# A change to a kernel

A Trainium2 kernel in raw Bass. Each change is traced through the code before it is run; then its result is given, and at the end why.

## The inputs

From the reference program:

~~~python
D_MODEL = 1024
BATCH = 1
SEQ = 1024
DEPTH = 1
CHUNK = 64
N_MIXERS = 3
N_HEADS = 16
HEAD_DIM = D_MODEL // N_HEADS
Q_BLOCK = 128
SG_CHUNK = 128
SG_WIDTH = D_MODEL
SG_GROUPS = 8
SG_GROUP_DIM = SG_WIDTH // SG_GROUPS
CONV_WIDTH = 31
D_FF = 4 * D_MODEL
N_A = (DEPTH + 2) // N_MIXERS
N_B = (DEPTH + 1) // N_MIXERS
N_C = DEPTH // N_MIXERS
EPS = 1e-6
D_MIX = D_MODEL
D_POOL = D_MIX // 4
POOL_WINDOWS = (2, 4, 8, 16)
N_POOL_GROUPS = len(POOL_WINDOWS)
POOL_GROUP = D_POOL // N_POOL_GROUPS
D_RWKV = D_MIX - D_POOL
HEAD_SIZE = 64
N_RWKV_HEADS = D_RWKV // HEAD_SIZE
D_DECAY_LORA = 64
D_AAA_LORA = 64
D_GATE_LORA = 128
D_RWKV_IN = 3 * D_RWKV + D_DECAY_LORA + D_AAA_LORA + D_GATE_LORA
D_IN = D_POOL + D_RWKV_IN
N_GROUPS = 4
EXPERTS_PER_GROUP = 8
N_EXPERTS = N_GROUPS * EXPERTS_PER_GROUP
TOP_K = 2
D_EXPERT = D_MODEL // 4
ROW_BLOCK = 128
LN_EPS = 1e-5
LNX_EPS = 64e-5
DEEPNORM_ALPHA = (2.0 * DEPTH) ** 0.25
DEEPNORM_BETA = (8.0 * DEPTH) ** -0.25
def setup_inputs(seed=0):
    out = dict(first_inputs(seed))
    for name, value in second_inputs(seed + 1).items():
        if name != "x":
            out[name + "_2"] = value
    return out
def setup_inputs(seed=0):
    import zlib
    import numpy as np
    out = dict(_drawn_inputs(seed))
    spreads = {}
    factors = {'norm_mix': 4.219,
     'fox_q_norm': 5.695,
     'fox_k_norm': 6.257,
     'a0_2': 4.622,
     'k_k_2': 23.644,
     'k_a_2': 3.193,
     'lnx_b_2': 28.92,
     'ln1_b_2': 3.768,
     'router_group_b_2': 4.998,
     'router_expert_b_2': 7.635,
     'ln2_b_2': 5.52,
     'w_up_2': 4.148,
     'lnx_g_2': 3.401}
    for name, (base, spread) in spreads.items():
        noise = np.random.default_rng([zlib.crc32(name.encode()), seed]).standard_normal(out[name].shape)
        drawn = base * np.exp(spread * noise) if base else spread * noise
        out[name] = __import__('jax').numpy.asarray(drawn.astype(out[name].dtype))
    for name, factor in factors.items():
        out[name] = (out[name] * factor).astype(out[name].dtype)
    return out
~~~

## The kernel

This version passes the check below. Parts that the changes do not touch are left out, as marked.

~~~python
from contextlib import ExitStack
import concourse.bass as bass
from concourse import mybir
F32 = mybir.dt.float32
BF16 = mybir.dt.bfloat16
I32 = mybir.dt.int32
U32 = mybir.dt.uint32
ALU = mybir.AluOpType
ACT = mybir.ActivationFunctionType
AX = mybir.AxisListType
P = 128
S = 1024
D = 1024
# ... lines 14 to 16 left out
HEADS = 16
# ... lines 18 to 32 left out
    def ps(self, name, shape, dt=F32):
        return self.stack.enter_context(self.nc.psum_tensor(f"{self.tag}_{name}", shape, dt))
    def sem(self, name):
        handle = self.stack.enter_context(self.nc.semaphore(f"{self.tag}_{name}"))
        USED.append(handle)
        return handle
# ... lines 39 to 80 left out
        last = nc.tensor.matmul(pmod[:, m:m + 1], lhsT=acc[m // KT][:, (m % KT) * P:(m % KT + 1) * P],
                                rhs=ones[:, 0:1], start=True, stop=True)
# ... lines 83 to 106 left out
def stage_norm_qkv(nc, x, cols1, w_ada, w_f, b_f, w_qkv, qk_gain, main, xres, modc, cols, silu, hT, wf, fb, ss, f_rows, gates, norm, gain, ident):
# ... lines 108 to 118 left out
    BLOCKS_OF = {"c11": (0, 0), "c22": (1, 1), "c21": (1, 0), "c12": (0, 1)}
    SQUARES = ("c11", "c22", "c21", "c12")
    with Scope(nc, "qkv") as s:
# ... lines 122 to 124 left out
        ps = s.ps("ps", [P, 8, NB])
# ... lines 126 to 167 left out
        with nc.Block() as block:
# ... lines 169 to 188 left out
            def _(pe):
                def product(c, i, name):
# ... lines 191 to 197 left out
                    t1, t2 = i * P, NB + i * P
# ... lines 199 to 203 left out
                    weights = {"m1": lambda k: hT[:, k, t1:t1 + P], "m2": lambda k: hT[:, HK + k, t1:t1 + P],
                               "m5": lambda k: S1[k][:, i * P:(i + 1) * P], "m6": lambda k: S2[k][:, i * P:(i + 1) * P],
                               "m7": lambda k: hT[:, k, t2:t2 + P], "m4": lambda k: hT[:, HK + k, t2:t2 + P],
# ... lines 207 to 214 left out
                def turn(r):
# ... lines 216 to 246 left out
                for r in range(KT):
                    turn(r)
# ... lines 249 to 251 left out
                for r in range(KT, 2 * KT):
                    turn(r)
# ... lines 254 to 280 left out
            def _(act):
                def squares(c, i, name):
# ... lines 283 to 286 left out
                    t2, n2 = BLOCKS_OF[name]
                    at = c * QN + n2 * HN
                    nc.scalar.activation(sq, main[:, i + 4 * t2, at:at + HN], ACT.Square).then_inc(squared, 1)
# ... lines 290 to 349 left out
            def _(dve):
# ... lines 351 to 370 left out
                def block_of(c, i, name):
                    t2, n2 = BLOCKS_OF[name]
                    at = c * QN + n2 * HN
                    return main[:, i + 4 * t2, at:at + HN]
# ... lines 375 to 377 left out
                def reduce_squares(c, i, name):
                    t2, n2 = BLOCKS_OF[name]
                    dve.wait_ge(squared, square_at(c, i, name))
                    h = (c * QN + n2 * HN) // HD
                    nc.vector.tensor_reduce(ss[:, i + 4 * t2, h:h + HPB], sq.rearrange("p (h d) -> p h d", d=HD),
# ... lines 383 to 549 left out
def stage_attention(nc, x, xres, qkv, norm, gain, tail, f_rows, w_ada, w_o, silu, ada_acc, ident, ident16, future16):
    first = attention_turns()
    with Scope(nc, "att") as s:
# ... lines 553 to 558 left out
        rwide = tail[:, 2 * D:3 * D].rearrange("p (a b c) -> p a b c", a=2, b=4)
        rT = tail[:, 3 * D:3 * D + NB]
        wa = s.sb("wa", [P, 2, D])
        score = s.ps("score", [P, 4, NB])
        turn = s.ps("turn", [P, 2, NB])
# ... lines 564 to 578 left out
        with nc.Block() as block:
# ... lines 580 to 603 left out
            def _(pe):
                def turn_qk(p, r):
# ... lines 606 to 610 left out
                    for j in range(4):
                        last = nc.tensor.transpose(turn[:, 0, j * P:(j + 1) * P], qkv[:, 4 * (r % 2) + j, cols(r // 2, p)], ident[:])
# ... lines 613 to 634 left out
                def turn_p(g, c):
                    i = tile_of(g)
                    for h in range(2):
# ... lines 638 to 641 left out
                        for j in range(4 * c, min(4 * c + 4, i + 1)):
                            last = nc.tensor.transpose(turn[:, h, (j % 4) * P:(j % 4 + 1) * P],
# ... lines 644 to 659 left out
                def turn_r(p, half):
                    pe.wait_ge(spread, 2 * p + half + 1)
                    pe.wait_ge(left[0], first["r", p, half])
                    for n in range(4):
                        last = nc.tensor.transpose(turn[:, 0, n * P:(n + 1) * P], rwide[:, half, n, :], ident[:])
# ... lines 665 to 687 left out
            def _(dve):
# ... lines 689 to 705 left out
                def take_p(g, c):
# ... lines 707 to 710 left out
                    nc.vector.tensor_copy(probT[g % 2][:, 1, c * NB:c * NB + w], turn[:, 1, 0:w]).then_inc(left[1], 1)
# ... lines 712 to 755 left out
            def _(act):
                def take_qk(p, r):
                    act.wait_ge(turned[0], first["qk", p, r] + 1)
                    dst = qkv[:, 4 * (r % 2):4 * (r % 2) + 4, cols(r // 2, p)]
                    src = turn[:, 0, :].rearrange("p (a b) -> p a b", b=P)
# ... lines 761 to 764 left out
                def take_p(g, c):
# ... lines 766 to 769 left out
                    nc.scalar.copy(probT[g % 2][:, 0, c * NB:c * NB + w], turn[:, 0, 0:w]).then_inc(left[0], 1)
                def take_r(p, half):
# ... lines 772 to 774 left out
                    nc.scalar.copy(rT, turn[:, 0, :]).then_inc(left[0], 1)
# ... lines 776 to 803 left out
            def _(pool):
                def stage(p):
                    for w in range(2):
                        heads = slice(w * HEADS + 2 * p, w * HEADS + 2 * p + 2)
                        q = qkv[:, :, cols(w, p)].rearrange("p t (h d) -> p t h d", d=HD)
                        nc.gpsimd.tensor_tensor(q, q, norm[:, :, heads].unsqueeze(3).to_broadcast([P, TT, 2, HD]),
# ... lines 810 to 824 left out
QB = NB // 2
def finish_pass(nc, dve, C, gate, xres, t1, ended, base, copied):
# ... lines 827 to 852 left out
    yield from row(m5, t1 + 1, 1, at22)
# ... lines 854 to 856 left out
    yield from row(m1, t1, 0, at11)
# ... lines 858 to 860 left out
    yield from row(m4, t1 + 1, 0, at21)
# ... lines 862 to 865 left out
    yield from row(m3, t1, 1, at12)
def stage_out_mlp(nc, main, tail, early, w1, w2, w_head, xres, ada_acc, b_ada, cols, modc, gates, ones, ident):
# ... lines 868 to 872 left out
    with Scope(nc, "mlp") as s:
# ... lines 874 to 878 left out
        ps = s.ps("ps", [P, 8, NB])
# ... lines 880 to 888 left out
        T1, T2, T4 = (tail[:, n * D:(n + 1) * D].rearrange("p (k c) -> p k c", k=HK) for n in range(3))
# ... lines 890 to 892 left out
        in_tail = tail.rearrange("p (m c) -> p m c", c=NB)
# ... lines 894 to 906 left out
        out_copy = [in_pair[:, 3, :], tail[:, 2 * D:2 * D + NB]]
# ... lines 908 to 950 left out
        def last_user(place):
            users = []
            for n in range(2 * FPAIRS):
                users += [(n, name) for name in PRODUCTS]
                if 1 <= n <= 4:
                    users += [("turn", 2 * (n - 1)), ("turn", 2 * (n - 1) + 1)]
# ... lines 957 to 974 left out
        with nc.Block() as block:
# ... lines 976 to 1018 left out
            def _(pe):
# ... lines 1020 to 1024 left out
                def out_product(q, name):
# ... lines 1026 to 1028 left out
                    t1, t2 = 2 * q, 2 * q + 1
# ... lines 1030 to 1033 left out
                    rows, cols_of = {"m1": (main[:, t1, 0:NB], WO11), "m2": (main[:, t1, NB:D], WO21), "m5": (OS1, OT1),
                                     "m6": (OS2, OT2), "m7": (main[:, t2, 0:NB], WO12), "m4": (main[:, t2, NB:D], OT4),
                                     "m3": (OS4, WO22)}[name]
                    for k in range(HK):
                        last = nc.tensor.matmul(ps[:, out_bank(q, name), :], lhsT=rows[:, k * P:(k + 1) * P], rhs=cols_of[:, k, :],
                                                start=k == 0, stop=k == HK - 1)
                    last.then_inc(mm, 1)
                def turn_h(half, c):
# ... lines 1042 to 1047 left out
                    else:
                        b = turn_bank(c)
                        read_before(("turn", c))
# ... lines 1051 to 1053 left out
                def read_before(place):
# ... lines 1055 to 1057 left out
                    if user[0] == "turn":
# ... lines 1059 to 1080 left out
                def up_pair(half, j):
                    n = half * FPAIRS + j
                    b1, b2 = half * NB, half * NB + QB
# ... lines 1084 to 1091 left out
                    product(n, j, "m1", raw(0, 0), token(0, b1))
# ... lines 1093 to 1097 left out
                    product(n, j, "m7", sum_of(2), token(0, b2))
                    product(n, j, "m2", raw(0, HK), token(HK, b1))
                    pe.wait_ge(tokens, 4 * half + 4)
                    product(n, j, "m4", raw(1, HK), lambda k: T4[:, k, :])
                    product(n, j, "m3", sum_of(3), token(HK, b2))
                def down_product(g, j, name):
                    t1, t2 = ((2 * (g % 2) + e) * P for e in range(2))
# ... lines 1105 to 1109 left out
                    lhsT, rhs = {"m1": (raw(0, t1), weight(0, 0)), "m2": (raw(1, t1), weight(1, 0)),
                                 "m3": (S[:, 3 * P:4 * P], weight(1, 1)), "m4": (raw(1, t2), T[2]),
# ... lines 1112 to 1240 left out
            def _(dve):
# ... lines 1242 to 1296 left out
                def down_sums(g, j, i, x):
# ... lines 1298 to 1317 left out
                    else:
                        t1, t2 = ((2 * (g % 2) + e) * P for e in range(2))
                        A11, A12, A21, A22 = (hidden(2 * j + f)[:, t:t + P] for f, t in ((0, t1), (1, t1), (0, t2), (1, t2)))
# ... lines 1321 to 1451 left out
HS = 64
# ... lines 1453 to 1456 left out
LEVELS = 6
# ... lines 1458 to 1461 left out
class Steps:
    def __init__(self, sem, names):
        self.sem, self.names = sem, names.split()
    def at(self, i, name):
        return i * len(self.names) + self.names.index(name) + 1
class Early:
    def __init__(self, scope, par_all):
# ... lines 1469 to 1472 left out
        self.cst = scope.sb("cst", [P, 4 + LEVELS + 1, WIN])
        self.head_of = scope.sb("head_of", [P, 2])
        self.keep = scope.sb("keep", [P, 2 * P])
def stage_pool(nc, main, tail, early, head_cols, pool_w, inv_count, lora_in, gate, xres, y_dram, ident, pre, A):
# ... lines 1477 to 1479 left out
    with Scope(nc, "pool") as s:
# ... lines 1481 to 1484 left out
        ps = s.ps("ps", [P, 8, NB])
        ws = early.rearrange("p (n k c) -> p n k c", n=4, k=KT)
        xT = main[:, :, 2 * D:3 * D]
        copies = tail.rearrange("p (m c) -> p m c", c=NB)
# ... lines 1489 to 1498 left out
        with nc.Block() as block:
# ... lines 1500 to 1553 left out
            def _(act):
# ... lines 1555 to 1572 left out
                nc.scalar.activation(lora_in[0:HS, 0, :], lora_in[0:HS, 0, :], ACT.Tanh).then_inc(bent, 1)
# ... lines 1574 to 1582 left out
            def _(dve):
# ... lines 1584 to 1595 left out
                def pool_sums(half, n):
# ... lines 1597 to 1599 left out
                    for level in range(2 + 2 * n):
                        lo = start + (2 * lag - 1) * half
                        last = level == 1 + 2 * n
                        if last:
                            done(nc.vector.tensor_tensor(dst[HS:P, lo:hi], src[HS:P, lo:hi], src[HS:P, lo - lag:hi - lag], ALU.add))
                            done(nc.vector.tensor_copy(dst[0:HS, lo:hi], src[0:HS, lo:hi]))
# ... lines 1606 to 1630 left out
def stage_rwkv(nc, ps, main, tail, early, pre, w_rkv, lora_up, ln_rows, lora_in, w_mix, ident):
# ... lines 1632 to 1636 left out
    TOP = LEVELS - 1
    with Scope(nc, "rwkv") as s:
        ws, up, par_all, gains, cst, head_of, keep = pre.ws, pre.up, pre.par_all, pre.gains, pre.cst, pre.head_of, pre.keep
        xT, mixT = main[:, :, 2 * D:3 * D], main[:, :, 0:D]
        halves = tail[:, 768:768 + UNITS * NPAR]
        rest_ka = tail[:, 1024:1024 + UNITS * NPAR]
        rk_all = tail[:, 1280:1280 + 2 * UNITS].rearrange("p (u h) -> p u h", h=2)
        causal = cst[:, 0:4, :].rearrange("p a b -> p (a b)")
        level = [cst[:, 4 + n, :] for n in range(LEVELS)]
        same_place = cst[:, 4 + LEVELS, :]
# ... lines 1647 to 1656 left out
        bon = s.sb("bon", [P, 2, 2])
        AR = early[:, 12 * UT:16 * UT].rearrange("p (a b c) -> p a b c", a=2, b=2)
        KB = s.sb("KB", [P, 2, 2, P])
        tm = s.sb("tm", [P, 2, 3, P])
        GM = tail[:, 1536:2560].rearrange("p (h w n c) -> p h w n c", h=2, w=2, n=4)
        TI = tail[:, 0:256].rearrange("p (u c) -> p u c", u=4)
        TX = tail[:, 256:512].rearrange("p (u c) -> p u c", u=4)
        XS = tail[:, 512:768].rearrange("p (u c) -> p u c", u=4)
        AW = tail[:, 2560:3072].rearrange("p (u a c) -> p u a c", u=4, a=2)
        GH = tail[:, 3072:3584].rearrange("p (u a c) -> p u a c", u=4, a=2)
        QT = s.sb("QT", [P, NW, WIN])
        ZT = s.sb("ZT", [P, NW, HS])
        ST = s.sb("ST", [P, NW, HS])
        STF = s.sb("STF", [P, HS])
        Y = s.sb("Y", [P, 2, 2, HS])
        YN = s.sb("YN", [P, 2, 2, HS])
        BV = s.sb("BV", [P, 2, 2, HS])
        stats = s.sb("stats", [P, 4, 6])
        mv = s.sb("mv", [P, 4, 2])
        rstd = s.sb("rstd", [P, 3, 4])
        def mixed(u):
            n = min(u, UNITS - 1)
            return mixT[:, 2 + n // WPAIRS, n % WPAIRS * UT:(n % WPAIRS + 1) * UT]
        w_in = [s.sem("w_in_r"), s.sem("w_in_k"), s.sem("w_in_v")]
        mixed_first, rows_in = s.sem("mixed_first"), s.sem("rows_in")
        up_in, cleared, zeroed, mix_in = s.sem("up_in"), s.sem("cleared"), s.sem("zeroed"), s.sem("mix_in")
        pe_l = Steps(s.sem("pe_lora"), "wa")
        pe_a = Steps(s.sem("pe_make"), "g k kk_sum r v gram")
# ... lines 1685 to 1694 stand in the diff
                      "stf0 q st0 stf1 st1 stf2 st2 stf3 st3")
        pool_w = Steps(s.sem("pool_win"), "bv")
        pe_y = Steps(s.sem("pe_norm"), "back")
        act_y = Steps(s.sem("act_norm"), "y_root n0 n1 n2 n3")
        dve_y = Steps(s.sem("dve_norm"), "s0 s1 s2 s3 a0 a1 a2 a3 y_eps y_inv y_nb y_out")
        pool_y = Steps(s.sem("pool_norm"), "y_g y_bv")
        pool_a = Steps(s.sem("pool_make"), "rk")
        def units():
            return [(2 * h + w, w, h) for h in range(2) for w in range(2)]
        def rows(e):
            return slice(e * WIN, (e + 1) * WIN)
        def heads(h):
            return slice(h * HS, (h + 1) * HS)
        def places():
            return [(i, w, h, e) for i, w, h in units() for e in range(HALVES)]
        def crossed():
            return [(2 * h + w, w, h, e, e ^ h) for w in range(2) for h in range(2) for e in range(HALVES)]
        def quarters(w):
            return [(2 * h + w, h, e) for h in range(2) for e in range(HALVES)]
        def wait(eng, steps, unit, name):
            if not (isinstance(unit, int) and unit < 0):
                eng.wait_ge(steps.sem, steps.at(unit, name))
# ... lines 1717 to 1725 left out
        with nc.Block() as block:
# ... lines 1727 to 1743 left out
            def _(pe):
                A_BANK, B_BANK = 6, 7
                def body(q, col, new_pair, prev, win, nxt):
# ... lines 1747 to 1749 left out
                    def decay_and_rate(unit):
# ... lines 1751 to 1754 left out
                        for n in range(2):
                            last = nc.tensor.matmul(ps[:, 4 + n, 0:UT], lhsT=up[heads(n), n, :],
                                                    rhs=lora_in[heads(n), 0, bass.ds(unit % WPAIRS * UT, UT)], start=True, stop=True)
# ... lines 1758 to 1765 left out
                    def project(n, halves):
# ... lines 1767 to 1769 left out
                        if 0 in halves:
# ... lines 1771 to 1774 left out
                            else:
                                wait(pe, act_a, u, "g")
                                if win:
                                    wait(pe, act_w, q, "aw1")
                        for at in halves:
# ... lines 1780 to 1782 left out
                            for m in range(2):
                                last = nc.tensor.matmul(ps[heads(m), banks[half], 0:UT], lhsT=ws[heads(half), n, k, heads(m)],
                                                        rhs=columns(k, heads(half)), start=(k == 0), stop=(k == KT - 1))
                        if 2 * KT - 1 in halves:
                            last.then_inc(pe_a.sem, 1)
                    def gram(w):
                        for n in range(2):
                            at = (2 * w + n) * 2 * WIN
                            for i, h, e in quarters(w):
                                last = nc.tensor.matmul(ps[rows(e), 2 + h, at:at + 2 * WIN].rearrange("p (a b) -> p a b", a=2),
                                                        lhsT=KB[heads(h), w, 1 - n, rows(e)],
                                                        rhs=AR[heads(h), u % 2, :, w * P + e * WIN:w * P + (e + 1) * WIN],
                                                        start=True, stop=True)
                        return last
                    if win:
                        wait(pe, dve_a, q, "R")
                        wait(pe, dve_w, y, "st3")
                        for w in range(2):
                            for n, src in enumerate((AR[:, q % 2, 0, w * P:(w + 1) * P], KB[:, w, 1, :], KB[:, w, 0, :],
                                                     V[:, w * P:(w + 1) * P])):
                                last = nc.tensor.transpose(ps[:, w, n * P:(n + 1) * P], src, ident[:])
                        last.then_inc(pe_w.sem, 1)
                    if nxt:
                        if u < 2:
                            decay_and_rate(u)
                        if new_pair:
                            pe.wait_ge(up_in, 16 * new_pair)
                        wait(pe, act_a, u - 1, "v")
                        wait(pe, act_w, y, "y1")
# ... lines 1812 to 1824 stand in the diff
                                for e in range(HALVES):
                                    last = nc.tensor.matmul(ps[rows(e), h, at + w:at + w + 1],
                                                            lhsT=rows_of[heads(h), w * P + e * WIN:w * P + (e + 1) * WIN],
                                                            rhs=factor[heads(h), h:h + 1], start=True, stop=True)
                        return last
                    def between(l):
                        if l == 1:
                            project(0, range(0, 4))
                        if l == 2:
                            if win:
                                wait(pe, act_w, q, "aw1")
                                wait(pe, pool_a, q, "rk")
                                sums_by_head(0, RK, rk_all[:, q, :]).then_inc(pe_w.sem, 1)
                            if nxt:
                                wait(pe, act_a, u, "kk_sq")
                                sums_by_head(2, SQ, head_of).then_inc(pe_a.sem, 1)
# ... lines 1841 to 1846 left out
                        if l == 5:
                            if prev:
                                if nxt:
                                    wait(pe, dve_a, u, "n2")
                                elif win:
                                    wait(pe, dve_w, q, "bon")
# ... lines 1853 to 1855 left out
                                                               ident[:])
                                last.then_inc(pe_y.sem, 1)
                            project(2, range(11, 13))
                    def behind(l):
                        if l == 1:
                            project(0, range(4, 7))
                        if l == 2:
                            project(0, range(10, 13))
                        if l == 3:
                            project(2, range(1, 4))
                        if l == 4:
                            project(2, range(8, 11))
                    for l in range(1, LEVELS):
                        if win:
                            wait(pe, dve_w, q, f"ti{l - 1}")
                            for i, w, h, e, to in crossed():
# ... lines 1872 to 1877 stand in the diff
                            if l == 1:
                                wait(pe, act_w, q, "tx_1")
                            else:
                                wait(pe, dve_w, q, f"tx{l - 1}")
                            if l == TOP and nxt:
                                wait(pe, dve_a, u, "r_z")
                            for i, w, h, e, at in crossed():
                                if l < TOP:
                                    last = nc.tensor.matmul(ps[rows(e), 2 + h, w * WIN:(w + 1) * WIN], lhsT=TX[rows(at), i, :],
                                                            rhs=XS[rows(at), i, :], start=True, stop=True)
                                else:
                                    last = nc.tensor.matmul(ps[rows(at), 4, i * WIN:(i + 1) * WIN], lhsT=XS[rows(at), i, :],
                                                            rhs=TX[rows(at), i, :], start=True, stop=True)
                            last.then_inc(pe_w.sem, 1)
                        behind(l)
                    project(2, range(13, 16))
                    if not win:
# ... lines 1895 to 1900 left out
                    wait(pe, dve_w, q, f"tx{TOP}")
                    wait(pe, act_w, q, "aw1")
# ... lines 1903 to 1906 left out
                    for tile in range(2):
                        for i, w, h, e, at in crossed():
                            if w == tile:
                                last = nc.tensor.matmul(ps[rows(e), 4 - 2 * w + h, 0:P], lhsT=TX[rows(at), i, :],
                                                        rhs=AW[rows(at), i, :, :].rearrange("p a b -> p (a b)"), start=True, stop=True)
                        last.then_inc(pe_w.sem, 1)
                    def y_out(h, w, e):
                        return ps[rows(e), 6 + h, 0:HS]
                    def e_out(h, w, e):
                        return ps[heads(h), (4 if w == 0 else 0) + e, 0:HS]
                    def y_from_v(w):
                        for i, h, e in quarters(w):
                            nc.tensor.matmul(y_out(h, w, e), lhsT=GM[rows(e), h, w, 3, :], rhs=tm[rows(e), w, 2, heads(h)],
                                             start=True, stop=False)
                    def y_from_h(w):
                        for i, h, e in quarters(w):
                            last = nc.tensor.matmul(y_out(h, w, e), lhsT=GM[rows(e), h, w, 1, :], rhs=GH[rows(e), i, 1, :],
                                                    start=False, stop=False)
                        return last
                    def e_from_v(w):
                        for i, h, e in quarters(w):
                            nc.tensor.matmul(e_out(h, w, e), lhsT=tm[rows(e), w, 1, heads(h)], rhs=tm[rows(e), w, 2, heads(h)],
                                             start=True, stop=False)
                    def e_from_h(w):
                        for i, h, e in quarters(w):
                            last = nc.tensor.matmul(e_out(h, w, e), lhsT=tm[rows(e), w, 0, heads(h)], rhs=GH[rows(e), i, 1, :],
                                                    start=False, stop=False)
                        return last
                    def e_state(n):
                        for h in range(2):
                            last = nc.tensor.matmul(e_out(h, n // HALVES, n % HALVES), lhsT=ZT[heads(h), n, :], rhs=ST[heads(h), n, :],
                                                    start=False, stop=True)
                        last.then_inc(pe_w.sem, 1)
                    def y_state(n):
                        for h in range(2):
                            last = nc.tensor.matmul(y_out(h, n // HALVES, n % HALVES), lhsT=QT[heads(h), n, :], rhs=ST[heads(h), n, :],
# ... lines 1943 to 1946 left out
                    else:
                        wait(pe, act_w, y, "y1")
                    y_from_v(0)
                    wait(pe, act_w, q, "gh0")
                    e_from_v(0)
                    wait(pe, act_w, q, "gh1")
                    for w in range(2):
                        for i, h, e in quarters(w):
                            last = nc.tensor.matmul(ps[heads(h), 2 + e, w * WIN:(w + 1) * WIN], lhsT=GH[rows(e), i, 0, :],
                                                    rhs=GM[rows(e), h, w, 1, :], start=True, stop=True)
                    last.then_inc(pe_w.sem, 1)
                    wait(pe, dve_w, q, "bon")
# ... lines 1959 to 1961 left out
                    for w in range(2):
                        for i, h, e in quarters(w):
                            last = nc.tensor.matmul(ps[heads(h), e, w * HS:(w + 1) * HS], lhsT=GH[rows(e), i, 0, :],
                                                    rhs=tm[rows(e), w, 0, heads(h)], start=True, stop=True)
                    last.then_inc(pe_w.sem, 1)
                    y_from_h(0)
                    e_from_h(0).then_inc(pe_w.sem, 1)
                    wait(pe, act_w, q, "z")
                    wait(pe, dve_w, y, "st3")
                    wait(pe, pe_w, q, "own0")
                    e_state(0)
                    e_from_v(1)
                    e_from_h(1).then_inc(pe_w.sem, 1)
                    wait(pe, dve_w, q, "st0")
                    e_state(1)
                    wait(pe, dve_w, q, "q")
                    y_state(0)
                    y_state(1).then_inc(pe_w.sem, 1)
# ... lines 1980 to 1982 left out
                    wait(pe, dve_w, q, "st1")
                    wait(pe, pe_w, q, "own1")
                    e_state(2)
                    wait(pe, act_w, q, "y0")
                    y_from_v(1)
                    y_from_h(1).then_inc(pe_w.sem, 1)
                    decay_and_rate(u + 1)
                    wait(pe, dve_w, q, "st2")
# ... lines 1991 to 1993 left out
                    wait(pe, pe_w, q, "own2")
                    y_state(2)
                    y_state(3).then_inc(pe_w.sem, 1)
                def mix_first(n):
                    if n == 0:
                        pe.wait_ge(mix_in, 32)
                        wait(pe, act_w, UNITS - 1, "y1")
                        wait(pe, dve_w, UNITS - 1, "st3")
# ... lines 2002 to 2009 left out
            def _(act):
                def body(q, col, new_pair, prev, win, nxt):
# ... lines 2012 to 2019 left out
                    def x_out(l):
                        if win:
                            wait(act, pe_w, q, f"x{l}")
                            if l == 1:
                                wait(act, act_w, q, "tx_1")
                            copy(act_w, XS[:].rearrange("p (h w) t -> p h (w t)", h=2), ps[:, 2:4, 0:2 * WIN])
# ... lines 2026 to 2028 left out
                        for n, (dst, col) in enumerate(((LW, W0), (SA, A0))):
                            nc.scalar.activation(dst[:], ps[:, 4 + n, 0:UT], ACT.Tanh, scale=0.5,
                                                 bias=halves[:, unit * NPAR + col:unit * NPAR + col + 1]).then_inc(act_a.sem, 1)
                    if u < 2:
                        rates(u)
                    if win:
                        wait(act, pe_w, q, "turn")
                        wait(act, pool_w, y, "bv")
                        copy(act_w, tm[:, :, 1:3, :], ps[:, 0:2, 2 * P:4 * P].rearrange("p w (a b) -> p w a b", a=2))
                        copy(act_w, AW[:, 0:2, 0, :], ps[:, 0:2, 0:HS])
                        for e in range(2):
                            copy(act_w, AW[rows(1 - e), 2:4, 0, :], ps[rows(e), 0:2, HS:P])
                        for w in range(2):
                            for h in range(2):
                                nc.scalar.activation(tm[:, w, 0, heads(h)], ps[:, w, P + h * HS:P + (h + 1) * HS], ACT.Identity,
                                                     scale=n2[:, w, h:h + 1]).then_inc(act_w.sem, 1)
# ... lines 2045 to 2050 stand in the diff
                        copy(act_a, mixed(u), ps[:, 7, UT:2 * UT])
                    if win:
# ... lines 2053 to 2059 stand in the diff
                             scale=halves[:, u * NPAR + K_A:u * NPAR + K_A + 1])
                        wait(act, dve_a, u, "k")
                        make(SQ[:], K, ACT.Square, scale=par_all[:, u * NPAR + K_K:u * NPAR + K_K + 1])
                        make(KK[:], K, ACT.Identity, scale=par_all[:, u * NPAR + K_K:u * NPAR + K_K + 1])
                        make(EP[:], LM[:], ACT.Exp)
                        make(EN[:], LM[:], ACT.Exp, scale=-1.0)
                        make(EX[:], EX[:], ACT.Exp)
                    if nxt:
                        make(fac_exp[:], fac_log[:], ACT.Exp)
                    x_out(2)
                    if prev:
                        wait(act, dve_y, y, "y_eps")
                        nc.scalar.activation(rstd[:, 1, :], rstd[:, 0, :], ACT.Sqrt).then_inc(act_y.sem, 1)
                    x_out(3)
                    if nxt:
                        wait(act, pe_a, u, "r")
                        copy(act_a, Z[:, 0, 1:], bank(6))
# ... lines 2077 to 2081 left out
                    x_out(4)
                    x_out(5)
# ... lines 2084 to 2086 left out
                    if win:
                        for w in range(2):
                            wait(act, pe_w, q, f"gh{w}")
                            copy(act_w, GH[:].rearrange("p (h w) a d -> p h w (a d)", w=2)[:, :, w, :],
                                 ps[:, 4 - 2 * w:6 - 2 * w, 0:P])
                        wait(act, pe_w, q, "z")
                        copy(act_w, ZT[:].rearrange("p (w e) d -> p w e d", e=HALVES),
                             ps[:, 0:HALVES, 0:2 * HS].rearrange("p e (w d) -> p w e d", w=2))
                        for w in range(2):
                            wait(act, pe_w, q, ("y_half", "y")[w])
                            copy(act_w, Y[:, w, :, :], ps[:, 6:8, 0:HS])
# ... lines 2098 to 2102 left out
            def _(pool):
                def body(q, col, new_pair, prev, win, nxt):
# ... lines 2105 to 2115 left out
                    if win:
                        wait(pool, dve_w, q, "bon")
                        wait(pool, act_w, q, "b3")
                        tt(BV[:], tm[:, :, 2, :].rearrange("p w (h d) -> p w h d", h=2),
                           bon[:].unsqueeze(3).to_broadcast([P, 2, 2, HS]), ALU.mult).then_inc(pool_w.sem, 1)
# ... lines 2121 to 2125 left out
            def _(dve):
# ... lines 2127 to 2135 left out
                def body(q, col, new_pair, prev, win, nxt):
# ... lines 2137 to 2147 left out
                    def window(need, ins_of, *args, **kw):
                        if win:
                            if need:
                                wait(dve, dve_w, q, need)
                            ins_of(*args, **kw).then_inc(dve_w.sem, 1)
# ... lines 2153 to 2155 left out
                    def t_in(l):
                        if l < TOP:
                            get(pe_w, q, f"t{l}", win)
                            window(None, put, by_head(TI), block_of[l],
                                   ps[:, 2:4, 0:2 * WIN].rearrange("p h (w t) -> p h w t", w=2))
                            window(f"ti{l}", nc.vector.transpose, tail[:, 256:384], tail[:, 0:128])
                            for e in range(2):
                                window(None, nc.vector.transpose, tail[rows(1 - e), 384:512], tail[rows(e), 128:256])
                        else:
                            get(pe_w, q, f"u{l}", win)
                            window(f"tx{l - 1}", put, by_head(TX), block_of[l],
                                   ps[:, 4, 0:4 * WIN].rearrange("p (h w t) -> p h w t", h=2, w=2))
                    def col_of(n, table=par_all):
                        at = min(u, UNITS - 1) * NPAR + n
                        return table[:, at:at + 1]
                    get(pe_a, q, "gram", win)
                    if win:
                        wait(dve, dve_a, q, "n2")
                    for w in range(2):
                        for h in range(2):
                            window(None, stt, out=GM[:, h, w, 0:2, :].rearrange("p a b -> p (a b)"),
                                   in0=ps[:, 2 + h, 4 * w * WIN:(4 * w + 2) * WIN],
                                   scalar=n2[:, w, h:h + 1], in1=causal[:, 0:2 * WIN], op0=ALU.mult, op1=ALU.mult)
                    first = (TX[:, 0:2, :], XS[:, 2:4, :])
                    for h in range(2):
                        window("gb3", tt, first[h], GM[:, h, :, 0, :], level[0].unsqueeze(1).to_broadcast([P, 2, WIN]), ALU.mult)
                    for h in range(2):
                        window(f"ab{h}", tt, first[h], first[h], same_place.unsqueeze(1).to_broadcast([P, 2, WIN]), ALU.add)
                    window(None, tt, GM[:, :, :, 2:4, :].rearrange("p h w a b -> p (h w) (a b)"),
                           ps[:, 2:4, :].rearrange("p h (w a) -> p (h w) a", w=2)[:, :, 2 * WIN:4 * WIN],
                           causal[:, 2 * WIN:4 * WIN].unsqueeze(1).to_broadcast([P, 4, 2 * WIN]), ALU.mult)
                    window("tx0_0", nc.vector.transpose, tail[:, 0:128], tail[:, 256:384])
                    window("tx0", nc.vector.transpose, tail[:, 128:256], tail[:, 640:768])
                    get(act_w, y, "y1", prev)
                    for n in range(4):
                        norm(None, nc.vector.bn_stats, stats[:, n, :], Y[:, n // 2, n % 2, :])
                    for n in range(4):
                        norm("s3" if n == 0 else None, nc.vector.bn_aggr, mv[:, n, :], stats[:, n, :])
                    norm("a3", ts, rstd[:, 0, :], mv[:, :, 1], LNX_EPS, None, ALU.add)
# ... lines 2195 to 2203 stand in the diff
                    if new_pair is not None:
                        wait(dve, dve_a, u - 1, "carry")
                        nc.vector.memset(Z[:, :, 0:1], 0.0).then_inc(zeroed, 1)
                        dve.wait_ge(zeroed, new_pair + 1)
                    get(act_a, u, "k", nxt)
                    make(None, tt, T0[:], Z[:, 1, 0:UT], Z[:, 1, 1:], ALU.subtract)
                    get(pool_a, q, "rk", win and nxt)
                    make("k_d", stt, out=K, in0=T0[:], scalar=col_of(MU_K), in1=Z[:, 1, 1:], op0=ALU.mult, op1=ALU.add)
                    t_in(2)
                    get(act_a, u, "kk", nxt)
                    make(None, tt, K, K, AG[:], ALU.mult)
                    get(pe_w, q, "bonus", win)
                    get(pool_w, y, "bv", win and prev)
                    window(None, copy, bon[:].rearrange("p w h -> p h w"), ps[:, 0:2, 0:2])
                    get(pe_a, u, "kk_sum", nxt)
                    get(act_w, q, "b3", win and nxt)
# ... lines 2220 to 2224 left out
                    t_in(3)
# ... lines 2226 to 2228 left out
                    t_in(4)
# ... lines 2230 to 2237 left out
                    t_in(5)
                    get(act_a, u, "ex", nxt)
                    get(pe_w, q, "turn", win)
# ... lines 2241 to 2243 left out
                    get(dve_a, q, "fac_in", win)
                    window(None, ts, STF[:], ST[:, 0, :], fac_in[:, 0:1], None, ALU.mult)
# ... lines 2246 to 2250 left out
                    get(pe_w, q, "q", win)
                    window(None, tt, QT[:].rearrange("p (w e) t -> p w e t", e=HALVES),
                           ps[:, 2:2 + HALVES, 0:2 * WIN].rearrange("p e (w t) -> p w e t", w=2),
                           AR[:, q % 2, 1, :].rearrange("p (w e t) -> p w e t", w=2, e=HALVES), ALU.add)
                    def state_in(n):
                        get(pe_w, q, f"e{n}", win)
                        window(f"stf{n}", stt, out=ST[:, n + 1, :], in0=ps[:, (4, 0)[n // HALVES] + n % HALVES, 0:HS],
                               scalar=fac_in[:, n:n + 1], in1=STF[:], op0=ALU.mult, op1=ALU.add)
                        if n + 1 < NW - 1:
                            window(f"st{n}", ts, STF[:], ST[:, n + 1, :], fac_in[:, n + 1:n + 2], None, ALU.mult)
# ... lines 2261 to 2264 left out
                    if new_pair is not None or not nxt:
                        window("st2", nc.vector.memset, STF[:], 0.0)
                        get(pe_w, q, "e3", win)
                        window(None, nc.vector.memset, ST[:, 0, :], 0.0)
                    else:
                        window("st2", ts, STF[:], ST[:, NW - 1, :], fac_exp[:, 0:1], None, ALU.mult)
                        get(pe_w, q, "e3", win)
                        window("stf3", stt, out=ST[:, 0, :], in0=ps[:, HALVES - 1, 0:HS], scalar=fac_exp[:, 0:1], in1=STF[:],
# ... lines 2273 to 2321 left out
def stage_mix_route(nc, ps, mixT, ws, rows, hres, h_dram, w_router, b_router, counts_in, tok_of_row, routing, w_gu, w_d, gu, dn,
# ... lines 2323 to 2327 left out
    with Scope(nc, "mixr") as s:
# ... lines 2329 to 2338 left out
        both = s.sb("both", [P, TT, EXPERTS])
# ... lines 2340 to 2353 left out
        with nc.Block() as block:
# ... lines 2355 to 2368 left out
            def _(pe):
# ... lines 2370 to 2374 left out
                def turn(t):
# ... lines 2376 to 2411 left out
                for t in range(1, TT):
# ... lines 2413 to 2416 left out
                    turn(t - 1)
# ... lines 2418 to 2425 left out
                turn(TT - 1)
# ... lines 2427 to 2455 left out
            def _(dve):
# ... lines 2457 to 2463 left out
                def normalise(t):
# ... lines 2465 to 2470 left out
                    layer_norm_steps(nc, dve, h, stats, mv, rows[:, 0, :], rows[:, 1, :], t, done, root_ready, rooted)
# ... lines 2472 to 2537 left out
def stage_experts_combine(nc, h_dram, w_gu, w_d, gu, dn, xg, over, tok_of_row, routing, y_dram, room, rows, diag, hres, dest, wgt, ln_rows,
# ... lines 2539 to 2541 left out
    with Scope(nc, "ex") as s:
# ... lines 2543 to 2558 left out
        ps = s.ps("ps", [P, 2 * RING, NB])
        px, pg, ph, py = (ps[:, 2 * n:2 * n + 2, :] for n in range(4))
# ... lines 2561 to 2582 left out
        with nc.Block() as block:
            @block.sync
            def _(sp):
# ... lines 2586 to 2592 left out
                for n in range(2):
                    sp.dma_start(rows[:, n, :], ln_rows[n].partition_broadcast(P)).then_inc(r_in, 16)
# ... lines 2595 to 2672 left out
            def _(pe):
# ... lines 2674 to 2693 left out
                def p_turn_x(b, n, turn):
                    pe.wait_ge(x_in[n], 16 * turn)
                    pe.wait_ge(pipe.x_taken, b + 1)
                    turn_x(pipe, b, n)
                def p_up(b, n, turn):
                    pe.wait_ge(w_in[n], 32 * turn)
# ... lines 2700 to 2769 left out
            def _(act):
# ... lines 2771 to 2785 left out
                def p_take_y(b, n, turn):
                    act.wait_ge(pipe.downed, b + 3)
                    act.wait_ge(y_out[n % 2], 16 * turn)
# ... lines 2789 to 2826 left out
            def _(dve):
# ... lines 2828 to 2843 left out
                def p_take_y(b, n, turn):
                    dve.wait_ge(pipe.downed, b + 3)
                    dve.wait_ge(y_out[n % 2], 16 * turn)
                    take_y(pipe, b, n)
                def finish(t):
# ... lines 2849 to 2852 left out
                    nc.vector.scalar_tensor_tensor(out=hres[:, t, :], in0=y[:, t % 2, :], scalar=mv[:, t, 3:4], in1=rows[:, 1, :],
# ... lines 2854 to 2943 left out
                for t in range(TT):
# ... lines 2945 to 2953 left out
                    nc.vector.scalar_tensor_tensor(out=y[:, t % 2, :], in0=hres[:, t, :], scalar=mv[:, t, 1:2], in1=rows[:, 0, :],
# ... lines 2955 to 2959 left out
def first_program(nc, A, scope, xres, f_rows, consts):
# ... lines 2961 to 2974 left out
    tail = scope.sb("tail", [P, 7 * NB])
    ada_acc = [gates[:, 0, :], tail[:, 0:D], tail[:, D:2 * D], gates[:, 1, :]]
    stage_attention(nc, A["x"], xres, main, norm, gain, tail, f_rows, A["w_ada"], A["w_o"], silu, ada_acc, ident, ident16, future16)
    early = scope.sb("early", [P, 8 * NB])
    stage_out_mlp(nc, main, tail, early[:], A["w1"], A["w2"], A["w_head"], xres, ada_acc, A["b_ada"], cols, modc, gates, ones, ident)
    return main, tail, early[:], gates, norm[:]
def second_program(nc, A, scope, main, tail, early, gates, norm, xres, h_dram, y_dram, out_rows, consts):
    ident, ones, cumul = consts[:3]
    with Scope(nc, "mixing") as x:
        with Scope(nc, "pre") as p:
            pre = Early(p, norm.rearrange("p t h -> p (t h)")[:, 0:PAIRS * WPAIRS * NPAR])
            stage_pool(nc, main, tail, early, A["head_cols"], A["pool_w"], A["inv_count"], gates, gates[:, 1, :], xres, y_dram, ident, pre, A)
            ps = x.ps("ps", [P, 8, NB])
            stage_rwkv(nc, ps, main, tail, early, pre, A["w_rkv"], A["lora_up"], A["ln1"], gates, A["w_mix"], ident)
# ... lines 2989 to 2998 left out
    diag = tail[:, 0:2 * D].rearrange("p (c t n) -> p c t n", c=2, t=TT)
# ... lines 3000 to 3006 left out
def layouts_second(np, I):
# ... lines 3008 to 3033 left out
    for l in range(LEVELS):
        n = 1 << l
        row, column = (dst, src) if 0 < l < LEVELS - 1 else (src, dst)
        masks.append((row // (2 * n) == column // (2 * n)) & (row // n < column // n))
    cst = np.stack([m.astype(np.float32) for m in masks + [src == dst]], axis=1)
    heads = (a[:, None] // 64 == np.arange(2)[None, :]).astype(np.float32)
    keep = np.broadcast_to((t[:2 * P] % WIN != 0).astype(np.float32), (P, 2 * P))
    return {
        "w_head": chunks(head, P).transpose(1, 0, 2, 3), "head_cols": head_cols, "pool_w": pool_w, "inv_count": inv_count,
        "w_rkv": rkv, "lora_up": up, "unit_cols": unit_cols, "window_consts": cst, "head_consts": heads, "scan_keep": keep, "lnx_g": I["lnx_g_2"][0],
# ... lines 3044 to 3073 left out
def kernel(**inputs):
# ... lines 3075 to 3077 left out
    I = {k: np.asarray(v) for k, v in inputs.items()}
# ... lines 3079 to 3081 left out
    for name, a in L.items():
        a = np.ascontiguousarray(a)
        arrays[f"in_{name}"] = a
        A[name] = nc.dram_tensor(f"in_{name}", a.shape, mybir.dt.from_np(a.dtype), kind="ExternalInput").ap()
    out = nc.dram_tensor("out_0", (1, S, D), F32, kind="ExternalOutput").ap()
    h_rows = nc.dram_tensor("h_rows", (S, D), F32, kind="Internal").ap()
    f_rows = nc.dram_tensor("f_rows", (HEADS, S), F32, kind="Internal").ap()
    y_rows = nc.dram_tensor("y_rows", (ROWS, D), F32, kind="Internal").ap()
    USED.clear()
    with Scope(nc, "all") as g:
        consts = constants(nc, g)
        xres = g.sb("xres", [P, TT, D])
        main, tail, early, gates, norm = first_program(nc, A, g, xres, f_rows, consts)
        clear_semaphores(nc)
        second_program(nc, A, g, main, tail, early, gates, norm, xres, h_rows, y_rows, out.rearrange("b s d -> (b s) d"), consts)
    r = _run(nc, [arrays], core_ids=[0])
    return r.results[0]["out_0"]
~~~

## The check

Each version is built for the chip and then run in the instruction-level simulator with its race detector on. The run must end, and the outputs must be finite and agree with the reference within bounds. A version can fail by a data race, a semaphore race, a deadlock, NaN or inf, wrong values, a read of memory that it has not written, or a refusal by the build. The simulator fills memory that was never written with NaN and refuses most reads of bytes that still belong to an earlier tile.

## Change 1, to the kernel above

~~~diff
--- before.py
+++ after.py
@@ -1685,10 +1685,10 @@
         act_a = Steps(s.sem("act_make"), "w a k g ag kk_sq kk ep en ex fac r v")
         dve_a = Steps(s.sem("dve_make"), "lw scan lm lx ends fac ends_on k_d k k_a sq_max n2 "
                       "r_z r_d r sakk A B K v_z v_d v R carry fac_in")
-        pe_w = Steps(s.sem("pe_win"), "turn ak_v x1 t1 x2 bonus t2 " +
+        pe_w = Steps(s.sem("pe_win"), "turn x1 ak_v t1 x2 bonus t2 " +
                      " ".join(f"x{l} t{l}" for l in range(3, TOP)) + f" x{TOP} u{TOP} gh0 gh1 q z own0 "
                      "e0 own1 e1 y_half e2 own2 e3 y")
-        act_w = Steps(s.sem("act_win"), "tmkv aw0 aw0_0 aw0_1 b0 b1 b2 b3 tx_0 tx_1 aw1 " + " ".join(f"x{l}" for l in range(1, LEVELS)) +
+        act_w = Steps(s.sem("act_win"), "tmkv aw0 aw0_0 aw0_1 b0 b1 b2 b3 tx_0 tx_1 x1 aw1 " + " ".join(f"x{l}" for l in range(2, LEVELS)) +
                       " gh0 gh1 z y0 y1")
         dve_w = Steps(s.sem("dve_win"), "gb0 gb1 gb2 gb3 ab0 ab1 tx0_0 tx0 gk ti0_0 ti0 ti1 tx1_0 tx1_1 tx1 ti2 tx2_0 tx2_1 tx2 bon "
                       "ti3 tx3_0 tx3_1 tx3 ti4 tx4_0 tx4_1 tx4 tx5 "
@@ -1812,13 +1812,6 @@
                         nc.tensor.matmul(ps[:, B_BANK, UT:2 * UT], lhsT=up[:, 2, :], rhs=lora_in[:, 1, bass.ds(col, UT)],
                                          start=True, stop=True).then_inc(pe_a.sem, 1)
                         project_keys()
-                    if win:
-                        wait(pe, act_w, q, "b3")
-                        wait(pe, dve_w, q, "gk")
-                        for i, w, h, e, to in crossed():
-                            last = nc.tensor.matmul(ps[rows(to), h, w * HS:(w + 1) * HS], lhsT=GM[rows(e), h, w, 2, :],
-                                                    rhs=tm[rows(e), w, 2, heads(h)], start=True, stop=True)
-                        last.then_inc(pe_w.sem, 1)
                     def sums_by_head(at, rows_of, factor):
                         for w in range(2):
                             for h in range(2):
@@ -1872,6 +1865,13 @@
                                 last = nc.tensor.matmul(ps[rows(to), 2 + h, w * WIN:(w + 1) * WIN], lhsT=GM[rows(e), h, w, 0, :],
                                                         rhs=TI[rows(e), i, :], start=True, stop=True)
                             last.then_inc(pe_w.sem, 1)
+                            if l == 1:
+                                wait(pe, act_w, q, "b3")
+                                wait(pe, dve_w, q, "gk")
+                                for i, w, h, e, to in crossed():
+                                    last = nc.tensor.matmul(ps[rows(to), h, w * HS:(w + 1) * HS], lhsT=GM[rows(e), h, w, 2, :],
+                                                            rhs=tm[rows(e), w, 2, heads(h)], start=True, stop=True)
+                                last.then_inc(pe_w.sem, 1)
                         between(l)
                         if win:
                             wait(pe, act_w, q, f"x{l}")
@@ -2045,6 +2045,7 @@
                         wait(act, dve_w, q, "tx0")
                         for e in range(2):
                             copy(act_w, TX[rows(1 - e), 2:4, :], XS[rows(e), 2:4, :])
+                    x_out(1)
                     if nxt:
                         wait(act, pe_a, u, "k")
                         copy(act_a, Z[:, 1, 1:], bank(7))
@@ -2053,7 +2054,6 @@
                         wait(act, pe_w, q, "ak_v")
                         copy(act_w, AW[:].rearrange("p (h w) a d -> p h w a d", h=2)[:, :, :, 1, :],
                              ps[:, 0:2, 0:2 * HS].rearrange("p h (w d) -> p h w d", w=2))
-                    x_out(1)
                     if nxt:
                         wait(act, act_a, u, "a")
                         make(AG[:], SA[:], ACT.Identity, bias=rest_ka[:, u * NPAR + K_A:u * NPAR + K_A + 1],
@@ -2195,9 +2195,9 @@
                     get(act_a, u, "a", nxt)
                     make(None, ts, LW[:], LW[:], 0.5 * DECAY, 0.5 * DECAY, ALU.mult, ALU.add)
                     make("lw", nc.vector.tensor_tensor_scan, L[:], keep[:], LW[:], 0.0, ALU.mult, ALU.add)
+                    t_in(1)
                     make("scan", tt, windows(LM), windows(L), windows(L)[:, :, MID:MID + 1].to_broadcast([P, NW, WIN]), ALU.subtract)
                     make("lm", tt, EX[:], LM[:], LW[:], ALU.subtract)
-                    t_in(1)
                     make("lm", copy, ends[:, 1:NW + 1], windows(LM)[:, :, WIN - 1])
                     make("ends", tt, fac_log[:], ends[:, 0:NW], windows(L)[:, :, MID], ALU.add)
                     make("fac", copy, ends[:, 0:1], ends[:, NW:NW + 1])
~~~

### Trace

1. Hunks in order.
   - Hunk 1: `pe_w` goes from `turn ak_v x1 t1` to `turn x1 ak_v t1`. `act_w` places `x1` before `aw1`, and its join now starts at 2.
   - Hunk 2: the `ak_v` matmuls (PSUM banks 0 and 1, columns 0:128) leave the place before the level loop.
   - Hunk 3: the same matmuls return at l == 1, after the `x1` matmuls (banks 2 and 3), with both waits.
   - Hunks 4 and 5: `x_out(1)` (reads banks 2:4, writes XS) moves ahead of the `k` copy and the `aw1` copy.
   - Hunk 6: DVE's `t_in(1)` moves ahead of the LM and EX instructions.

2. Do the `pe_w` names match the increments? For a window q, PE issues the turn transposes (+1, place 1), the `x1` loop (+1, place 2), the `ak_v` loop (+1, place 3), then `between(1)`, then the `t1` loop (+1, place 4). `between(1)` calls only `project(0, range(0, 4))`, whose printed increment is on `pe_a` and only when `2 * KT - 1 in halves`. At l = 2 come `x2`, `bonus`, `t2`, as listed. At l = 5 come `x5` and `u5`. The count agrees with the new string, and PE completes matmuls in order.

3. Do the `act_w` names match? The tm copy is `tmkv` and AW gives `aw0`, `aw0_0`, `aw0_1`. Four scaled activations give `b0` to `b3`, and two TX copies give `tx_0`, `tx_1`. Then `x_out(1)` copies once (`x1`), and the AW half copies once (`aw1`). Next are `x2`, `x3`, `x4`, `x5`, which is what `range(2, LEVELS)` with LEVELS = 6 yields. The string keeps a space after `aw1`, and " gh0" opens with one, so no names fuse.

4. Can ACT, now blocking on `x1` earlier, starve PE? `x1` waits on `wait(pe, dve_w, q, f"ti{l - 1}")`, that is `ti0`. On DVE, `ti0` comes from the second `nc.vector.transpose`, after `gb0..gb3`, `ab0`, `ab1`, `tx0_0`, `tx0` and `gk`. None of the printed waits before it (`gram`, `n2`, and the dve_w names) needs `k`, `g` or `aw1` of this body.

   Before `x1`, PE also runs the lora matmul and `project_keys()`. Part of their waits is left out. However, ACT's `wait(act, pe_a, u, "k")` comes before its `g` and `aw1`, in old and new code alike. A wait in those PE lines for ACT's `k`, `g` or `aw1` would therefore already have closed a cycle. ACT's `tx_1` and everything earlier still precede the new block, so such waits would also be met. No cycle there.

5. Does the rest of the l = 1 chain run dry? After `x1`, PE waits for `b3` (ACT, before `x_out(1)`) and `gk` (DVE, already implied by `ti0`). It then issues `ak_v`. `between(2)` reaches `wait(pe, act_w, q, "aw1")`. ACT by then can pass `x_out(1)` because `x1` is done, pass `k` because `project_keys` is done, copy `g`, and pass `ak_v` because that increment precedes the wait in PE's stream. So `aw1` arrives. Before that, PE waits for `x1` and `tx_1`, both earlier on ACT than `aw1`, and issues `t1`.
   The printed line `between(l)` follows the new block.

6. Is XS overwritten too early? XS is tail 512:768. Its readers before `x_out(1)` are the ACT copies `copy(act_w, TX[rows(1 - e), 2:4, :], XS[rows(e), 2:4, :])` and DVE's transpose from `tail[:, 640:768]`, which is `ti0`. ACT's own reads are fenced by `wait(act, act_w, q, "tx_1")`. DVE's read is fenced through `x1`, which PE issues only after `ti0`. PE's reads of XS in `t1` follow the `x1` wait. All readers are ordered.

7. PSUM banks 2 and 3: could `x1` land before their old reader is finished? The former `b3` and `gk` waits stood ahead of it, and `b3` no longer does. Banks 2 and 3 hold the gram product, read by DVE's GM instructions up to `gk`; `ti0` lies after `gk`. ACT's reads guarded by `b3` are `ps[:, 0:2, ...]`, which `x1` does not touch. ACT's copy of banks 2:4 may overlap PE's `ak_v`, but that writes banks 0 and 1. The Trainium skill, on PSUM, says accesses to different banks run clean.

8. Banks 0 and 1 under `ak_v`: the turn readers end with `b3`, still awaited. The next writers are `sums_by_head(0, ...)` and `sums_by_head(2, ...)` at l == 2; the first comes behind `wait(pe, act_w, q, "aw1")`, and with win the second also has that wait.
   The row-tile hazard: in `crossed()`, `to = e ^ h`, so in one bank the two row tiles e = 0 and 1 write different 64-partition halves, different quadrants. Its neighbours are now `x1` (banks 2 and 3) and `project(0)`. That projection writes banks 6 and 4, which `ak_v` does not touch.

9. Which waits lost an implication? A wait on ACT's `x1` used to imply `aw1`, `g` and `k`. The only printed user is PE ahead of the level-1 matmuls, which read TX and XS and write banks 2 and 3, none of them AW. The `gh` matmuls wait for `aw1` explicitly, and so does `bonus`. With win but no nxt, `between(1)` may project nothing, yet `between(2)` still has the explicit wait. ACT's wait on `x1` no longer implies `ak_v`; it names `ak_v` itself before the AW copy. Nothing printed is left uncovered.

10. DVE's move: `t_in(1)` gets `t1` before LM is made. Does `t1` need LM? Its matmuls wait for `x1` and `tx_1`. ACT's EP, EN and EX, which read LM and EX, come after `aw1` in ACT's stream and do not gate `t1`. `kk_sq` and pool's `rk` gate only l = 2. The earlier `get(act_a, u, "a", nxt)` refers to `rates`, done at the body's start for u < 2; for later units the call is left out, but it stood before `t_in(1)` in the old order too. No loop forms.

11. Sequence counts on DVE: the moved block increments only `dve_w` (`ti1`, `tx1_0`, `tx1_1`, `tx1`), and the lines it crosses are `make` calls with `dve_a` names. Each stream keeps its order. LM still waits for `scan`, EX for `lm`, the ends copy for `lm`, and fac_log for `ends`; no fence depended on `t_in(1)` standing between them. TI is overwritten after `t1`, which follows PE's `x1` reads, and TX is rewritten only after `t1` has read it.

12. Weighing: operands, shapes and engines are those of the moved instructions, so no legality question arises. The riskiest new access is the earlier write of XS by `x_out(1)`, closed by `wait(act, pe_w, q, f"x{l}")` together with PE's wait for `ti0`. The next is the `aw1` handshake, closed by `ak_v` being issued before `between(l)`. Remaining doubt sits in the left-out lines of `project_keys` and `project`. The forecast is that the version passes.

Verdict before the run: it passes the check (chance of passing: 94 in 100).

### Result

The version passed the check.

## Why change 1 passed

A near version failed with a data race:

~~~text
PsumBankConflict: PSUM bank conflict (core 0): PE WRITE(mixing_ps) and the earlier DVE READ(mixing_ps) both use PSUM bank 2, partitions 0-31, and nothing orders them: the earlier instruction is DVE instruction #2098 and engine PE is only synchronized with DVE instructions through #2097.
Prior Instruction I-23170 : DVE TensorTensor out=[dt.float32@all_tail_set+1664:[[3584, 128], [256, 4], [1, 128]]] in=[dt.float32@mixing_ps_set+1152:[[4096, 128], [256, 4], [1, 128]], dt.float32@pre_cst_set+128:[[704, 128], [0, 4], [1, 128]]] op=AluOpType.mult  update:S[rwkv_dve_win]++1
[cut]
~~~

From that version to this one:

~~~diff
--- before.py
+++ after.py
@@ -1691,5 +1691,5 @@
         act_w = Steps(s.sem("act_win"), "tmkv aw0 aw0_0 aw0_1 b0 b1 b2 b3 tx_0 tx_1 x1 aw1 " + " ".join(f"x{l}" for l in range(2, LEVELS)) +
                       " gh0 gh1 z y0 y1")
-        dve_w = Steps(s.sem("dve_win"), "gb0 gb1 gb2 gb3 ab0 ab1 tx0_0 tx0 ti0_0 ti0 gk ti1 tx1_0 tx1_1 tx1 ti2 tx2_0 tx2_1 tx2 bon "
+        dve_w = Steps(s.sem("dve_win"), "gb0 gb1 gb2 gb3 ab0 ab1 tx0_0 tx0 gk ti0_0 ti0 ti1 tx1_0 tx1_1 tx1 ti2 tx2_0 tx2_1 tx2 bon "
                       "ti3 tx3_0 tx3_1 tx3 ti4 tx4_0 tx4_1 tx4 tx5 "
                       "stf0 q st0 stf1 st1 stf2 st2 stf3 st3")
@@ -2182,9 +2182,9 @@
                     for h in range(2):
                         window(f"ab{h}", tt, first[h], first[h], same_place.unsqueeze(1).to_broadcast([P, 2, WIN]), ALU.add)
-                    window("tx0_0", nc.vector.transpose, tail[:, 0:128], tail[:, 256:384])
-                    window("tx0", nc.vector.transpose, tail[:, 128:256], tail[:, 640:768])
                     window(None, tt, GM[:, :, :, 2:4, :].rearrange("p h w a b -> p (h w) (a b)"),
                            ps[:, 2:4, :].rearrange("p h (w a) -> p (h w) a", w=2)[:, :, 2 * WIN:4 * WIN],
                            causal[:, 2 * WIN:4 * WIN].unsqueeze(1).to_broadcast([P, 4, 2 * WIN]), ALU.mult)
+                    window("tx0_0", nc.vector.transpose, tail[:, 0:128], tail[:, 256:384])
+                    window("tx0", nc.vector.transpose, tail[:, 128:256], tail[:, 640:768])
                     get(act_w, y, "y1", prev)
                     for n in range(4):
~~~

The easiest place to break was PSUM banks 2 and 3. PE writes `x1` there through `ps[rows(to), 2 + h, w * WIN:(w + 1) * WIN]`, and DVE's masked GM product reads `ps[:, 2:4, :]`, so that read must be finished first. The change moves the explicit `wait(pe, dve_w, q, "gk")` from ahead of the level loop to behind the `x1` matmuls. Only `wait(pe, dve_w, q, f"ti{l - 1}")` now guards them. It suffices because `dve_w` reads "tx0 gk ti0_0 ti0" and DVE issues the GM product before the two transposes, so the count for `ti0` includes `gk`.

The near version issued those transposes first ("tx0 ti0_0 ti0 gk"). The wait for `ti0` then stopped one DVE instruction short, matching "DVE instruction #2098" against "through #2097". The operands fit: tail+1664 is GM's 1536 plus 128, and mixing_ps+1152 is bank 2 (1024) plus 128. The PE instruction is not printed; it is likely an `x1` matmul.

The deciding rule is the Trainium skill's PSUM page: two engines must not access one bank and quadrant at once. The code supplies the order.

On a chip. No chip run of this version is shown, and a pass in the simulator leaves that open.

The trace in hindsight. The deciding step is 7, with step 5's "already implied by `ti0`": the GM product at `gk` precedes `ti0`, so `x1` cannot land on banks 2 and 3 early. The near run confirms this is the order that matters. Step 6's list of the readers of XS is incomplete: DVE's in-place add on `first[h]` also reads `XS[:, 2:4, :]`, but it precedes `ti0` on DVE and is fenced the same way. Step 12 ranks XS as the riskiest access, whereas the run points to banks 2 and 3, which step 7 had closed. Steps 4, 5, 8, 9 and 10 partly rest on left-out lines: the waits in `project_keys`, the condition before `aw1` in `project`, its `banks`, and the later `rates` calls. The pass settles for the simulator that no such wait closes a cycle or leaves a race there.

To carry over. When a matmul group is moved together with its semaphore waits, check the matmuls it now stands behind: each must still be ordered after every other engine's last access to the PSUM banks and quadrants it writes, for example by a count that includes that access.
